# A change to a kernel

A Trainium2 kernel in raw Bass. Each change is traced through the code before it is run; then its result is given, and at the end why.

## The inputs

From the reference program:

~~~python
D_MODEL = 1024
BATCH = 1
SEQ = 1024
DEPTH = 1
N_MIXERS = 2
EPS = 1e-6
ATT_Q_HEADS = 16
ATT_KV_HEADS = 4
ATT_GROUP = ATT_Q_HEADS // ATT_KV_HEADS
ATT_HEAD_DIM = 64
WINDOW = 128
ATT_BLOCK = 128
REL_BUCKETS = 32
REL_MAX_DIST = 128
RET_HEADS = 4
RET_QK_DIM = D_MODEL // RET_HEADS
RET_V_DIM = 2 * RET_QK_DIM
RET_CHUNK = 128
ROPE_BASE = 10000.0
FFN_HIDDEN = -(-8 * D_MODEL // (3 * 256)) * 256
CHUNK = 64
N_MOD = 6
M_HEADS = 4
M_QK_DIM = 128
M_V_DIM = 256
M_QK_WIDTH = M_HEADS * M_QK_DIM
M_V_WIDTH = M_HEADS * M_V_DIM
CONV_WIDTH = 4
A_HEADS = 8
Q_LORA = 384
KV_LORA = 256
QK_NOPE = 128
QK_ROPE = 64
V_HEAD = 128
A_V_WIDTH = A_HEADS * V_HEAD
ROPE_THETA = 10000.0
Q_BLOCK = 128
N_BRANCHES = 2
IN_SIZES = (M_QK_WIDTH, M_QK_WIDTH, M_V_WIDTH, M_V_WIDTH, M_HEADS, M_HEADS,
            Q_LORA, KV_LORA, QK_ROPE, N_BRANCHES * D_MODEL)
D_IN = sum(IN_SIZES)
IN_SPLIT_POINTS = tuple(sum(IN_SIZES[:i + 1]) for i in range(len(IN_SIZES) - 1))
N_GROUPS = 4
def setup_inputs(seed=0):
    out = dict(first_inputs(seed))
    for name, value in second_inputs(seed + 1).items():
        if name != "x":
            out[name + "_2"] = value
    return out
def setup_inputs(seed=0):
    import zlib
    import numpy as np
    out = dict(_drawn_inputs(seed))
    spreads = {}
    factors = {'att_sink': 64.0,
     'mix_norm_pre': 3.931,
     'mix_norm_post': 2.864,
     'ffn_norm_pre': 2.675,
     'ffn_norm_post': 3.423,
     'mod_b_2': 3.458,
     'norm1_g_2': 8.0,
     'conv_b_2': 8.0,
     'igate_b_2': 64.0,
     'fgate_b_2': 7.545,
     'q_norm_g_2': 8.0,
     'kv_norm_g_2': 8.0,
     'w_uq_2': 3.751,
     'norm2_g_2': 5.39,
     'b_group_2': 7.762,
     'b_router_2': 8.0,
     'final_norm_g_2': 7.517}
    for name, (base, spread) in spreads.items():
        noise = np.random.default_rng([zlib.crc32(name.encode()), seed]).standard_normal(out[name].shape)
        drawn = base * np.exp(spread * noise) if base else spread * noise
        out[name] = __import__('jax').numpy.asarray(drawn.astype(out[name].dtype))
    for name, factor in factors.items():
        out[name] = (out[name] * factor).astype(out[name].dtype)
    return out
~~~

## The kernel

This version passes the check below. Parts that the changes do not touch are left out, as marked.

~~~python
from contextlib import ExitStack
import numpy as np
import concourse.bass as bass
from concourse import mybir
F32 = mybir.dt.float32
F32R = mybir.dt.float32r
I32 = mybir.dt.int32
U32 = mybir.dt.uint32
ACT = mybir.ActivationFunctionType
ALU = mybir.AluOpType
AX = mybir.AxisListType
P = 128
D = 1024
KD = D // P
S = 1024
NB = S // P
HALF = 512
EPS = 1e-6
FFN = 2816
KF = FFN // P
KIB = 1024
BASE = 16512
X_AT = BASE
A_AT = X_AT + 32 * KIB
B_AT = A_AT + 64 * KIB
W_AT = B_AT + 64 * KIB
C_AT = W_AT + 24 * KIB
FREE_AT = C_AT + 4 * KIB
# ... lines 29 to 43 left out
    def place(self, name, shape, dt, at):
        return self.nc.alloc_sbuf_tensor_at(name, shape, dt, offset=at)
    def sem(self, name):
        s = self.nc.alloc_semaphore(name=name)
        self.sems.append(s)
        return s
# ... lines 50 to 53 left out
    def weights(self, name, kw, raw_at=None):
        at = W_AT if raw_at else W_AT + 8 * kw
        raw = self.place(name + "_w_raw", [P, 2, kw], F32, raw_at or W_AT)
        hi = self.place(name + "_w_hi", [P, 2, kw], F32R, at)
        lo = self.place(name + "_w_lo", [P, 2, kw], F32R, at + 8 * kw)
# ... lines 59 to 64 left out
    def __init__(self, chip, name, w_dram, kw, hi, lo, raw=None):
        self.chip, self.w_dram, self.hi, self.lo = chip, w_dram, hi, lo
        self.raw = chip.place(name + "_first_raw", [P, kw], F32, FREE_AT + 5 * KIB)[:] if raw is None else raw
        self.arrived, self.hi_made = chip.sem(name + "_arrived"), chip.sem(name + "_first_hi")
# ... lines 69 to 80 left out
    EARLY = 6
    def __init__(self, chip, name, w_dram, w, halves, early=EARLY):
        self.early = early
        self.nc, self.w_dram, self.halves = chip.nc, w_dram, halves
        self.raw, self.hi, self.lo = (t[:, 0, :] for t in w)
        self.arrived, self.hi_made, self.lo_made = (chip.sem(f"{name}_next_{x}") for x in ("arrived", "hi_made", "lo_made"))
    def on_sp(self, sp):
        sp.dma_start(self.raw, self.w_dram[0, :, :]).then_inc(self.arrived, 16)
    def on_act(self, act):
        self.halves.round(range(0, 1))
        act.wait_ge(self.arrived, 16)
        self.nc.scalar.copy(self.hi, self.raw).then_inc(self.hi_made, 1)
        self.halves.round(range(1, self.early))
# ... lines 94 to 100 left out
    def __init__(self, chip, name, w_dram, cond_at, mod_at, places, cols=384, slots=1):
        self.chip, self.w_dram, self.cond_at, self.mod_at, self.COLS, self.slots = chip, w_dram, cond_at, mod_at, cols, slots
# ... lines 103 to 108 left out
        self.w_in = [chip.sem(f"{name}_w_in{u}") for u in range(slots)]
# ... lines 110 to 118 left out
        for w, part in zip(self.w, (slice(0, cut), slice(cut, KD * self.COLS))):
# ... lines 120 to 169 left out
    root, done = (chip.sem(f"{name}_{s}") for s in ("root", "done"))
    sums = chip.psum[:, bank:bank + n // HALF, :].rearrange("p h t -> p (h t)")
# ... lines 172 to 175 left out
    def on_act(act):
        act.wait_ge(summed, 1)
        nc.scalar.activation(out[:], sums, ACT.Sqrt, scale=1.0 / width, bias=chip.eps[:, 0:1]).then_inc(root, 1)
    return on_dve, on_act
def norm_modulate(chip, name, xs, n_k, n, load_x=None, update=None, gain=None, scale_col=None, shift_col=None,
# ... lines 181 to 183 left out
    ring = [chip.place(f"{name}_ring{u}", [P, n], F32, W_AT + 4 * u * KIB) for u in range(4)]
    tt = [chip.place(f"{name}_t{u}", [P, n], F32, at) for u, at in
          enumerate((FREE_AT + 5 * KIB, FREE_AT + 9 * KIB, W_AT + 16 * KIB, W_AT + 20 * KIB))]
    rstd = chip.place(f"{name}_rstd", [P, n], F32, FREE_AT)
    coef = chip.place(name + "_coef", [P, KD], F32, FREE_AT + 13 * KIB + 128)
    q = {s: chip.sem(f"{name}_{s}") for s in ("x_sent", "coef", "square", "paired", "used", "summed", "t", "full_a", "full_d",
                                               "hi", "lo")}
    x_in = [chip.sem(f"{name}_x_in{u}") for u in range(4)]
# ... lines 192 to 194 left out
        y_summed, x_new = chip.sem(name + "_y_summed"), chip.sem(name + "_x_new")
# ... lines 196 to 205 left out
        engine.tensor_tensor(lo[:, k, :], full(k), hi[:, k, :].bitcast(F32), ALU.subtract).then_inc(q["lo"], 1)
# ... lines 207 to 210 left out
    with nc.Block() as block:
# ... lines 212 to 270 left out
        def _(dve):
# ... lines 272 to 305 left out
            for k in range(n_k + 2):
                if k < n_k:
# ... lines 308 to 311 left out
                    if k % 2 == 1:
                        dve.wait_ge(q["t"], n_t)
                        free_ring(dve, k)
                        if scale_col is not None:
# ... lines 316 to 318 left out
                            nc.vector.tensor_scalar(full(k), tt[k % 4][:], coef[:, k:k + 1], None, ALU.mult).then_inc(q["full_d"], 1)
                if whole is None and 2 <= k and k - 2 < n_k:
# ... lines 321 to 334 stand in the diff
    two_early = halves is not None and halves.splits
    own_first = two_early and halves.pair
    second_early = halves is not None and halves.between is not None
    def sums(u):
        return chip.psum[:, 2 * u:2 * u + nh, :].rearrange("p h t -> p (h t)")
    n_pairs = (n_m + 1) // 2
    tail = chunks * (n_m - 2 * (n_pairs - 1))
    def pairs(engine, body, unroll=False):
# ... lines 343 to 352 left out
    with nc.Block() as block:
        @block.sync
        def _(sp):
            if ready:
                sp.sem_inc(w_in[0], 16)
            if "sp" in start:
                start["sp"](sp)
            def load(s, slot):
                sp.wait_ge(hi_made, s + 1)
                sp.wait_ge(lo_made, s + 1)
                sp.dma_start(w_raw[:, slot, :], w_dram[ds(s), :, :].rearrange("m p n -> p (m n)")).then_inc(w_in[slot], 16)
            def body(j, is_last, steps):
                for v in range(steps):
                    load(per * j + v, v % 2)
# ... lines 367 to 385 stand in the diff
                pairs(sp, body)
            if ahead:
                ahead.end_sp(sp)
            if following:
                sp.wait_ge(hi_made, per * (n_pairs - 1) + tail + 1)
                sp.wait_ge(lo_made, per * (n_pairs - 1) + tail + 1)
                following.on_sp(sp)
# ... lines 393 to 395 left out
        def _(act):
            def split(slot, s, arrived):
                act.wait_ge(w_in[slot], arrived)
                act.wait_ge(used, s + 1)
                nc.scalar.copy(w_hi[:, slot, :], w_raw[:, slot, :]).then_inc(hi_made, 1)
            if halves and halves.splits:
                halves.on_act(act, lambda slot=0: split(slot, slot, 16))
            else:
                if not ready:
                    split(0, 0, 16)
                if halves:
                    halves.on_act(act, (lambda: split(1, 1, 16)) if second_early else None)
# ... lines 408 to 423 left out
            if ahead:
                act.wait_ge(lo_made, per * (n_pairs - 1) + tail + 2)
# ... lines 426 to 429 left out
        def _(pool):
            if "pool" in start:
                start["pool"](pool)
            def body(j, is_last, steps, first=False):
                for v in range(steps):
# ... lines 435 to 442 left out
                    for part in range(parts):
                        cols = slice(part * width, (part + 1) * width)
                        last = nc.gpsimd.tensor_tensor(w_lo[:, v % 2, cols], w_raw[:, v % 2, cols], w_hi[:, v % 2, cols].bitcast(F32),
# ... lines 446 to 480 left out
        def _(pe):
# ... lines 482 to 486 left out
            def body(j, is_last, steps, first=False):
                for v in range(steps):
# ... lines 489 to 501 left out
                    mm.then_inc(used, 1)
# ... lines 503 to 511 left out
            elif halves:
                body(0, False, per, first=True)
                with pe.Fori(1, n_pairs - 1) as j:
                    body(j, False, per)
                body(n_pairs - 1, True, tail)
            else:
                pairs(pe, body, unroll)
            if "pe" in end:
                end["pe"](pe)
# ... lines 521 to 527 stand in the diff
    squared, added, copied, coef_made = (chip.sem(f"{name}_{x}") for x in ("squared", "added", "copied", "coef_made"))
    x_in = chip.sem(name + "_x_in")
# ... lines 530 to 536 left out
    def end_dve(dve):
        dve.wait_ge(squared, KD + 1)
        dve.wait_ge(added, KD + 1)
# ... lines 540 to 551 left out
    def on_pe(pe, j, u):
        if beside:
            beside.on_pe(pe, j, u)
        if other:
            other.on_pe(pe, 2 * j + u)
    def end_sp(sp):
# ... lines 558 to 567 stand in the diff
        act.wait_ge(used, done)
        act.wait_ge(added, 2 * j + u + 1)
        nc.scalar.activation(sq[u][:], sums, ACT.Square).then_inc(squared, 1)
        if gate_col is None:
            nc.scalar.copy(tile_of(y, 2 * j + u), sums).then_inc(copied, 1)
        elif spill is None:
            nc.scalar.activation(tile_of(y, 2 * j + u), sums, ACT.Identity, scale=coef[:, ds(2 * j + u)]).then_inc(copied, 1)
        else:
            if j >= 1:
                act.wait_ge(y_sent[u], 16 * j)
            nc.scalar.activation(y_ring[u][:], sums, ACT.Identity, scale=coef[:, ds(2 * j + u)]).then_inc(copied, 1)
            act.wait_ge(copied, 2 * j + u + 3)
            act.dma_start(spill[2 * j + u, :, :], y_ring[u][:]).then_inc(y_sent[u], 16)
        if other:
            other.on_act(act, 2 * j + u)
    def start_dve(dve):
        if gate_col is not None:
            nc.vector.tensor_tensor(coef[:], chip.mod[:, gate_col:gate_col + KD], post_gain, ALU.mult).then_inc(coef_made, 1)
        nc.vector.memset(acc[:], 0.0).then_inc(added, 1)
        nc.vector.memset(sq[1][:], 0.0).then_inc(squared, 1)
    def on_dve(dve, j, u, sums, used, done):
        if beside:
            beside.on_dve(nc.vector, j, u)
        if following and 2 * j + u == KD - 1:
            following.on_dve(dve)
        dve.wait_ge(squared, 2 * j + u + 1)
        dve.wait_ge(added, 2 * j + u + 1)
        nc.vector.tensor_tensor(acc[:], acc[:], sq[1 - u][:], ALU.add).then_inc(added, 1)
        if other:
# ... lines 597 to 605 stand in the diff
    FIRST_ORDER = ("gate_a", "gate_b")
    ORDER = ("sum2", "sum1", "sum3", "sum4", "up_b")
    def __init__(self, chip, w_dram, w_out_dram, w_out, y, y_acc, x_dram, g_dram, m2_dram, s0_dram):
        self.chip, self.nc, self.w_dram, self.y, self.y_acc, self.x_dram = chip, chip.nc, w_dram, y, y_acc, x_dram
        self.g_dram, self.m2_dram, self.s0_dram = g_dram, m2_dram, s0_dram
        place = chip.place
# ... lines 612 to 625 left out
        self.sum = {f"sum{n + 1}": place(f"fi_sum{n + 1}", [P, HALF], F32, A_AT + (48 + 2 * n) * KIB) for n in range(4)}
        def two(name, at, step=2):
            return [place(f"fi_{name}{u}", [P, HALF], F32, at + step * u * KIB) for u in range(2)]
        self.m2_out, self.s0_out = two("m2_out", FREE_AT), two("s0_out", FREE_AT + 14 * KIB)
        self.m2 = two("m2", FREE_AT + 12 * KIB)
        self.s0 = [place("fi_s0_0", [P, HALF], F32, A_AT + 62 * KIB), place("fi_s0_1", [P, HALF], F32, FREE_AT + 16 * KIB)]
        self.v, self.w, self.u = two("v", FREE_AT, 6), two("w", FREE_AT + 2 * KIB, 6), two("u", FREE_AT + 4 * KIB, 6)
        self.g = [two("g0_", W_AT + 16 * KIB), two("g1_", W_AT + 20 * KIB)]
        self.rstd_y = place("fi_rstd_y", [P, 2, HALF], F32, FREE_AT + 4 * KIB)
        self.rstd = place("fi_rstd", [P, HALF], F32, FREE_AT + 8 * KIB)
        self.t = two("t", FREE_AT + 10 * KIB)
        self.coef = place("fi_coef", [P, 2, KD], F32, FREE_AT + 18 * KIB)
        self.sq = two("sq", B_AT + 60 * KIB)
        self.sq_sum = place("fi_sq_sum", [P, HALF], F32, B_AT + 58 * KIB)
        self.w_out = w_out
        self.out_raw = place("fi_out_raw", [P, KF // 2 * P], F32, A_AT + 56 * KIB)
        self.w_out_dram = w_out_dram
# ... lines 643 to 648 left out
        self.g_sent = [[chip.sem(f"fi_g{h}_sent{u}") for u in range(2)] for h in range(2)]
    def x(self, k, half):
        return self.chip.x[:, k, half * HALF:(half + 1) * HALF]
# ... lines 652 to 671 left out
    def on_sp(self, sp, early):
# ... lines 673 to 675 left out
        def load(j):
            sp.dma_start(self.raw[j % 2][:].rearrange("p m a n -> p m (a n)"),
                         self.w_dram[2 * j:2 * j + 2, :, :].rearrange("m p n -> p m n")).then_inc(self.raw_in[j % 2], 16)
# ... lines 679 to 684 left out
        def store(h, j):
            sp.wait_ge(q[("g0_made", "g1_made")[h]], j + 1)
            sp.dma_start(self.g_dram[h, j, :, :], self.g[h][j % 2][:]).then_inc(self.g_sent[h][j % 2], 16)
# ... lines 688 to 723 left out
        q, chip, mm_ = self.q, self.chip, self.nc.tensor.matmul
        def product(name, j, rows=False):
# ... lines 726 to 783 left out
        q, nc, chip = self.q, self.nc, self.chip
# ... lines 785 to 908 left out
    def on_dve(self, dve, early):
        q, v, chip = self.q, self.nc.vector, self.chip
# ... lines 911 to 931 left out
            v.tensor_tensor(self.x(k, half), self.x(k, half), self.t[k % 2][:], ALU.add).then_inc(q["x_new"], 1)
# ... lines 933 to 935 left out
            v.tensor_tensor(self.t[k % 2][:], self.x(k, half), self.rstd[:], ALU.mult).then_inc(q["t_made"], 1)
# ... lines 937 to 1020 left out
                    v.tensor_tensor(self.sq_sum[:], self.sq_sum[:], self.sq[k % 2][:], ALU.add).then_inc(q["added"], 1)
# ... lines 1022 to 1034 left out
        for j in range(KF):
            u, more = j % 2, j + 1 < KF
# ... lines 1037 to 1073 left out
            if j >= 2:
                dve.wait_ge(self.g_sent[1][u], 16 * (j // 2))
            v.tensor_tensor(self.g[1][u][:], self.w[u][:], self.u[u][:], ALU.mult).then_inc(q["g1_made"], 1)
            self.ended(dve, "up_b", j)
            dve.wait_ge(q["u3"], j + 1)
            v.tensor_tensor(self.v[u][:], self.result("up_b", j), self.v[u][:], ALU.add).then_inc(q["c21"], 1)
            dve.wait_ge(q["c21"], j + 1)
            dve.wait_ge(self.s0_in[u], 16 * (j // 2) + 16)
            if j >= 2:
                dve.wait_ge(self.g_sent[0][u], 16 * (j // 2))
            v.tensor_tensor(self.g[0][u][:], self.s0[u][:], self.v[u][:], ALU.mult).then_inc(q["g0_made"], 1)
            if more:
                lo("up_b", j + 1)
            if j == 2:
                dve.wait_ge(q["out_hi"], 1)
# ... lines 1089 to 1095 stand in the diff
            def _(sp):
                store = self.on_sp(sp, early)
# ... lines 1098 to 1103 stand in the diff
            @block.tensor
            def _(pe):
                self.on_pe(pe)
            @block.scalar
            def _(act):
                self.on_act(act, early)
# ... lines 1110 to 1112 left out
class LoadTiles:
    def __init__(self, tiles, free, until):
        self.tiles, self.free, self.until = tiles, free, until
    def on_act(self, act, m):
        if 1 <= m <= len(self.tiles.tiles):
            self.tiles.load(act, lambda: act.wait_ge(self.free, self.until), (m - 1,))
# ... lines 1119 to 1122 left out
class UpdateAndNorm:
    def __init__(self, chip, acc, y_dram, gain, scale_col, shift_col, x_dram):
        self.chip, self.acc, self.y_dram, self.gain, self.scale_col, self.shift_col, self.x_dram = \
# ... lines 1126 to 1196 stand in the diff
        elif m == 6:
            dve.wait_ge(self.inverted, 1)
# ... lines 1199 to 1205 stand in the diff
                                self.chip.mod[:, self.shift_col + k:self.shift_col + k + 1], ALU.mult, ALU.add)
    def on_pe(self, pe, m):
# ... lines 1208 to 1210 left out
        elif m == 5:
            pe.wait_ge(self.added, 7)
            self.chip.nc.tensor.matmul(self.chip.psum[:, 5, :], self.chip.ones[:], self.sum[:], start=True, stop=True)\
                .then_inc(self.summed, 1)
class LastNorm:
    splits = True
    pair = True
    between = None
    FIRST = (4, 5, 6, 7, 0, 1, 2, 3)
    def __init__(self, chip, y, y_acc, gain, scale_col, shift_col, hi, lo, x_dram):
        self.chip, self.y, self.y_acc, self.gain, self.scale_col, self.shift_col = chip, y, y_acc, gain, scale_col, shift_col
        self.hi, self.lo, self.x_dram = hi, lo, x_dram
        self.rstd_y = chip.place("ln_rstd_y", [P, HALF], F32, FREE_AT)
        self.rstd = chip.place("ln_rstd", [P, HALF], F32, FREE_AT + 2 * KIB)
# ... lines 1225 to 1232 left out
    def x(self, k, half=1):
        return self.chip.x[:, k, half * HALF:(half + 1) * HALF]
    def part(self, t, k, half):
        return t[:, k, half * HALF:(half + 1) * HALF]
    def first_pair(self, pe, w_hi, w_lo, hi, lo, w_lo_made, used):
        chip, mm_ = self.chip, self.chip.nc.tensor.matmul
# ... lines 1239 to 1245 left out
        def early(steps):
# ... lines 1247 to 1262 left out
    def on_act(self, act, split):
        chip = self.chip
        def early(steps):
# ... lines 1266 to 1292 left out
    def on_dve(self, dve, split_first):
        chip, v = self.chip, self.chip.nc.vector
        def early(steps):
# ... lines 1296 to 1315 left out
        v.reciprocal(self.rstd[:], self.rstd[:]).then_inc(self.inverted, 1)
        early(range(6, KD))
        dve.wait_ge(self.inverted, 2)
        dve.wait_ge(self.coef_made, 1)
        dve.wait_ge(self.x_new, KD)
        for k in range(KD + 1):
            if k < KD:
                if k >= 2:
                    dve.wait_ge(self.full_made, k - 1)
                v.tensor_tensor(self.t[k % 2][:], self.x(k), self.rstd[:], ALU.mult).then_inc(self.t_made, 1)
# ... lines 1326 to 1330 left out
def ffn(chip, w_in_dram, w_out_dram, mod_w_dram, att_y, att_acc, y_dram, x_dram, g_dram, m2_dram, s0_dram):
    w_out = chip.weights_in_turns("ffo", KF // 2 * P, A_AT + 16 * KIB)
    g = [chip.place(f"ff{h}_g", [P, KF, 2, HALF], F32R, A_AT + 32 * KIB) for h in range(2)]
    acc = [chip.place(f"ff{h}_yacc", [P, HALF], F32, FREE_AT + (14 + 2 * h) * KIB) for h in range(2)]
    y = chip.place("ff1_y", [P, KD, HALF], F32, A_AT)
    gate_up = Sevenths(chip, w_in_dram, w_out_dram, w_out, att_y, att_acc, x_dram, g_dram, m2_dram, s0_dram)
    first = TileHalves(chip, "ff0g", g_dram[0], gate_up.g_sent[0],
# ... lines 1338 to 1344 stand in the diff
    def later(half):
# ... lines 1346 to 1359 stand in the diff
BAND = 3 * P
BIG = -8.0e30
def token_major(chip, pe, a_hi, a_lo, w_hi, w_lo, n_k, width, before, summed, bank=0):
# ... lines 1363 to 1371 left out
class BandWeights:
    KW = KD * P
    TILES = 3 * 4
    def __init__(self, chip, w_dram):
        self.nc, self.w_dram = chip.nc, w_dram
        self.raw = chip.place("ba_raw", [P, 2, self.KW], F32, B_AT + 24 * KIB)
        self.hi = [chip.place(f"ba_w_hi{u}", [P, self.KW], F32R, W_AT + 8 * u * KIB) for u in range(2)]
        self.lo = [chip.place(f"ba_w_lo{u}", [P, self.KW], F32R, W_AT + (16 + 4 * u) * KIB) for u in range(2)]
        self.w_in = [chip.sem(f"ba_w_in{u}") for u in range(2)]
        self.hi_made, self.lo_made = chip.sem("ba_hi_made"), chip.sem("ba_lo_made")
    def load(self, sp, s):
        if s >= 2:
            sp.wait_ge(self.lo_made, s - 1)
        sp.dma_start(self.raw[:, s % 2, :], self.w_dram[s, :, :]).then_inc(self.w_in[s % 2], 16)
# ... lines 1386 to 1392 left out
def opening(chip, A, h_hi, h_lo, v, bias, bias_table_dram, weights):
# ... lines 1394 to 1399 left out
    ring = [chip.place(f"op_sq{u}", [P, S], F32, B_AT + (32 + 4 * u) * KIB) for u in range(4)]
    full = [chip.place(f"op_full{u}", [P, S], F32, FREE_AT + 4 * u * KIB) for u in range(2)]
    rstd = chip.place("op_rstd", [P, S], F32, FREE_AT + 8 * KIB)
# ... lines 1403 to 1420 left out
    x_in, sc_in, sh_in = ([chip.sem(f"op_{n}_in{u}") for u in range(4)] for n in ("x", "sc", "sh"))
# ... lines 1422 to 1611 left out
def band_attention(chip, weights, sink_dram, h_hi, h_lo, bias, v, y, ahead):
# ... lines 1613 to 1637 left out
        lo, hi = max(0, n - 1), min(NB, n + 2)
# ... lines 1639 to 1650 left out
    with nc.Block() as block:
# ... lines 1652 to 1751 left out
        def _(pe):
# ... lines 1753 to 1765 left out
            def scores(j):
# ... lines 1767 to 1771 left out
                for i in range(2):
                    rows = slice(i * DH, (i + 1) * DH)
# ... lines 1774 to 1809 left out
class Halves:
    splits = False
    def __init__(self, chip, name, y, hi, lo, n_k, slot=0, first=0, between=None):
        self.between = between
        self.nc, self.y, self.hi, self.lo, self.n_k, self.slot, self.first = chip.nc, y, hi, lo, n_k, slot, first
        self.hi_made, self.lo_made = chip.sem(name + "_hi_made"), chip.sem(name + "_lo_made")
# ... lines 1816 to 1823 left out
    def on_act(self, act, second=None):
        if second:
            self.round(range(self.first, self.between))
            second()
            self.round(range(self.between, self.n_k))
        else:
            self.round(range(self.first, self.n_k))
# ... lines 1831 to 1835 left out
class LateHalves(Halves):
    def __init__(self, chip, name, y, hi, lo, n_k, steps, y_made, slot):
        super().__init__(chip, name, y, hi, lo, n_k, slot, between=5)
        self.steps, self.y_made = steps, y_made
    def on_act(self, act, second=None):
        for k in range(self.n_k):
            if k == self.between:
                second()
                act.wait_ge(self.y_made, 4 * XH + 1)
            self.nc.scalar.copy(self.hi[:, k, :], self.y[:, k, :]).then_inc(self.hi_made, 1)
    def on_dve(self, dve):
        for step in self.steps:
            step(dve, XH - 1, 1)
        super().on_dve(dve)
class TileHalves(Halves):
    def __init__(self, chip, name, g_dram, sent, groups, hi, lo, first, between):
        super().__init__(chip, name, None, hi, lo, KF, first=first, between=between)
        self.g_dram, self.sent = g_dram, sent
        self.tiles = [tiles for tiles, _ in groups]
        self.whole = [chip.place(f"{name}_raw{n}", [P, len(tiles), HALF], F32, at) for n, (tiles, at) in enumerate(groups)]
        self.arrived = [chip.sem(f"{name}_in{n}") for n in range(len(groups))]
        self.place_of = {k: (n, i) for n, tiles in enumerate(self.tiles) for i, k in enumerate(tiles)}
    def raw(self, k):
        n, i = self.place_of[k]
        return self.whole[n][:, i, :]
    def load(self, engine, wait, groups):
        wait()
        for n in groups:
            tiles = self.tiles[n]
            for k in tiles[-2:]:
                engine.wait_ge(self.sent[k % 2], 16 * (k // 2) + 16)
            engine.dma_start(self.whole[n][:], self.g_dram[tiles[0]:tiles[-1] + 1, :, :].rearrange("k p t -> p k t")).then_inc(self.arrived[n], 16)
    def round(self, ks):
        for k in ks:
            self.nc.scalar.wait_ge(self.arrived[self.place_of[k][0]], 16)
            self.nc.scalar.copy(self.hi[:, k, :], self.raw(k)).then_inc(self.hi_made, 1)
    def subtract(self, dve, ks):
        for k in ks:
            dve.wait_ge(self.hi_made, k + 1)
            self.nc.vector.tensor_tensor(self.lo[:, k, :], self.raw(k), self.hi[:, k, :].bitcast(F32),
# ... lines 1876 to 1879 left out
def latents(chip, A, h_hi, h_lo, lat, ckv_hi, ckv_lo, key_hi, key_lo, table, sums, weights, halves, kept):
    nc = chip.nc
    KEY, GATES, CQ = KV_K, KV_K + 1, KV_K + 2
    raw_at = B_AT + 40 * KIB
    sq = {0: chip.place("lat_sq0", [P, S], F32, B_AT + 8 * KIB), 1: chip.place("lat_sq1", [P, S], F32, B_AT + 12 * KIB),
          CQ: sums[0], CQ + 1: chip.place("lat_sq3", [P, S], F32, B_AT + 20 * KIB), CQ + 2: sums[1]}
    rstd = chip.place("ckv_rstd", [P, S], F32, B_AT + 48 * KIB)
# ... lines 1887 to 1891 left out
    def start_act(act):
        act.sem_inc(q["copied"], 2)
        act.dma_start(table[:], A["rope"]).then_inc(q["loaded"], 16)
        act.dma_start(fold[:], A["fold"]).then_inc(q["loaded"], 16)
        weights.load_v(act)
        act.wait_ge(halves.early_lo, KD)
        act.wait_ge(halves.lo_made, KD)
        act.dma_start(kept.dram, h_lo[:].bitcast(F32)).then_inc(kept.sent, 16)
    def on_act(act, j, u, sums, used, done):
# ... lines 1901 to 1964 left out
    def __init__(self, chip, tile):
        self.tile = tile
        self.dram = chip.nc.dram_tensor("h2_lo_kept", [P, KD, S], F32).ap()
        self.sent, self.back = chip.sem("kept_sent"), chip.sem("kept_back")
    def load(self, sp, first, end):
        sp.dma_start(self.tile[:, first:end, :].bitcast(F32), self.dram[:, first:end, :]).then_inc(self.back, 16)
# ... lines 1971 to 1975 left out
        self.hi = chip.place("la_w_hi", [P, self.WN], F32R, W_AT + 4 * KIB)
        self.lo = chip.place("la_w_lo", [P, self.WN], F32R, W_AT + 8 * KIB)
# ... lines 1978 to 1980 left out
        self.w_in, self.hi_made, self.lo_made, self.vw_in, self.vw_hi = \
# ... lines 1982 to 1994 left out
    def load(self, sp, h):
        sp.dma_start(self.raw[:], self.w_dram[ds(h), :, :].rearrange("h p n -> p (h n)")).then_inc(self.w_in, 16)
# ... lines 1997 to 2000 left out
        self.chip, self.w_dram, self.table_dram, self.kept = chip, w_dram, table_dram, kept
        width = 4 * Q_K * P
        self.raw = chip.place("tq_raw", [P, width], F32, A_AT + 14 * KIB)
        self.hi = chip.place("tq_w_hi", [P, width], F32R, A_AT + 20 * KIB)
        self.lo = chip.place("tq_w_lo", [P, width], F32R, A_AT + 26 * KIB)
# ... lines 2006 to 2012 left out
        self.w_in, self.w_hi, self.w_lo, self.table_in, self.projected, self.made, self.hi_made, self.lo_made = \
# ... lines 2014 to 2023 left out
    def store(self, sp, g):
        for r in range(2):
            sp.wait_ge(self.hi_made, 2 * g + r + 1)
            sp.dma_start(self.dram[2 + r, g * P:(g + 1) * P, :], self.part_hi[g][r][:].bitcast(F32)).then_inc(self.stored[g], 16)
        for r in range(2):
            sp.wait_ge(self.lo_made, 2 * g + r + 1)
            sp.dma_start(self.dram[r, g * P:(g + 1) * P, :], self.part_lo[g][r][:].bitcast(F32)).then_inc(self.stored[g], 16)
    def load(self, sp, h, out, arrived):
        for part in range(self.PARTS):
            sp.dma_start(out[part * 32:(part + 1) * 32, :].bitcast(F32), self.dram[part, ds(32 * h, 32), :]).then_inc(arrived, 16)
# ... lines 2034 to 2092 left out
    rstd = chip.place("cq_rstd", [P, S], F32, X_AT + 12 * KIB)
# ... lines 2094 to 2377 left out
    def __init__(self, chip, gates, bias_dram, rows_dram, g_cols, first):
        self.chip, self.gates, self.bias_dram, self.rows_dram, self.g_cols = chip, gates, bias_dram, rows_dram, g_cols
        self.first = first
        self.r = chip.place("gr_rows", [XH, 7, S], F32, X_AT + 4 * KIB)
        self.bias = chip.place("gr_bias", [XH, 2], F32, FREE_AT + 16 * KIB)
        self.g_blocks = chip.place("gr_blocks", [XH * NB, P], F32, FREE_AT + 17 * KIB)
        self.loaded, self.step, self.stored, self.g_in, self.g_turned = \
            (chip.sem("gr_" + s) for s in ("loaded", "step", "stored", "g_in", "g_turned"))
# ... lines 2386 to 2446 left out
    def __init__(self, chip, w_dram):
        self.nc, self.w_dram = chip.nc, w_dram
        self.raw = chip.place("ml_raw", [P, 2, KD * P], F32, X_AT + 4 * KIB)
        self.hi = chip.place("ml_hi", [P, 2, KD * P], F32R, X_AT + 12 * KIB)
        self.lo = chip.place("ml_lo", [P, 2, KD * P], F32R, X_AT + 20 * KIB)
        self.arrived = [chip.sem(f"ml_first_in{m}") for m in range(2)]
        self.hi_made = chip.sem("ml_first_hi")
    def on_sp(self, sp):
        for m in range(2):
            sp.dma_start(self.raw[:, m, :], self.w_dram[m, :, :]).then_inc(self.arrived[m], 16)
    def on_act(self, act):
        for m in range(2):
            act.wait_ge(self.arrived[m], 16)
            self.nc.scalar.copy(self.hi[:, m, :], self.raw[:, m, :]).then_inc(self.hi_made, 1)
# ... lines 2461 to 2484 left out
    later = chip.place("ml_later", [P, P], F32, FREE_AT + 17 * KIB)
# ... lines 2486 to 2494 left out
    w_in = [chip.sem(f"ml_w_in{u}") for u in range(2)]
# ... lines 2496 to 2499 left out
        first = max(c * HALF, j * P)
# ... lines 2501 to 2525 left out
            nc.vector.tensor_tensor(t1[:, i, :], sums_of(i, c), rc[:, 1, :], ALU.mult).then_inc(s_["t_made"], 1)
# ... lines 2527 to 2681 left out
                        nc.vector.tensor_copy(wsum[:, c, :], wt[:, u % 2, :]).then_inc(s_["added"], 1)
# ... lines 2683 to 2818 left out
    def on_sp(sp, j, u):
        m = 2 * j + u
        sp.wait_ge(halves.lo_made, m + 1)
        sp.wait_ge(x_in[u], 16 * j + 16)
        sp.dma_start(tile_of(chip.x, m), load_x[:, ds(m), :].rearrange("p m t -> p (m t)")).then_inc(x_in[u], 16)
    def start_act(act):
        act.sem_inc(summed, 1)
    def on_act(act, j, u, sums, used, done):
        act.wait_ge(added, 2 * j + u + 3)
        act.wait_ge(summed, 2 * j + u + 1)
        nc.scalar.activation(sq[u][:], tile_of(chip.x, 2 * j + u), ACT.Square).then_inc(squared, 1)
# ... lines 2830 to 2846 left out
NE = G * EPG
N_MORE = (TOPK * S - NE) // P
N_BLK = NE + N_MORE
# ... lines 2850 to 3186 left out
def experts_programs(chip, raw, xg, h_tm_dram, sums_dram, more_rows, token_ids, slot_w, weights, in_blk, of_blk, combine):
# ... lines 3188 to 3190 left out
    LAST = N_BLK - 1
# ... lines 3192 to 3530 left out
    def start_act(self, act):
        self.chip.nc.scalar.activation(self.warm[:], self.chip.ones[:, 0:1], ACT.Sqrt)
# ... lines 3533 to 3583 left out
def two_blocks(nc, A):
    with ExitStack() as ctx:
# ... lines 3586 to 3588 left out
        x_mid = nc.dram_tensor("x_mid", [P, KD, S], F32).ap()
# ... lines 3590 to 3759 left out
~~~

## The check

Each version is built for the chip and then run in the instruction-level simulator with its race detector on. The run must end, and the outputs must be finite and agree with the reference within bounds. A version can fail by a data race, a semaphore race, a deadlock, NaN or inf, wrong values, a read of memory that it has not written, or a refusal by the build. The simulator fills memory that was never written with NaN and refuses most reads of bytes that still belong to an earlier tile. The race detector takes semaphore waits and drains, with what follows from them, as order. Queue order serves between TensorE's matmuls and transposes, except in the row-tile case below; on another engine it does not order a compute instruction's write after an earlier compute instruction's read, whatever the distance. It also counts as data races, when nothing orders them, two engines on one PSUM bank and 32-partition quadrant, reads included; two matmuls from different row tiles of one tiling mode into one bank and quadrant; and two Pool instructions in which different Q7 cores both read or both write the same 16 partitions, the cores being counted from each operand's start partition. A wait on an engine's compute instruction covers its earlier compute instructions. Most reads of SBUF or PSUM bytes last written under another tensor's name are refused, padding included.

## Change 1, to the kernel above

~~~diff
--- before.py
+++ after.py
@@ -321,14 +321,14 @@
                     make_lo(nc.vector, k - 2)
 def gemm(chip, name, w_dram, n_m, n_k, hi, lo, n, banks_read, on_act=None, on_dve=None, on_pool=None,
          on_sp=None, on_pe=None, start=None, end=None, chunks=1, raw_at=None, halves=None, unroll=False, w=None, ahead=None,
-         following=None, first_sp=None, second_sp=None):
+         following=None, first_sp=None, second_sp=None, second_in=None):
     nc = chip.nc
     start, end = start or {}, end or {}
     nh = n // HALF
     n_kc = n_k // chunks
     w_raw, w_hi, w_lo = w or chip.weights(name, n_kc * P, raw_at)
     ready = 1 if w else 0
-    w_in = [chip.sem(f"{name}_w_in{u}") for u in range(2)]
+    w_in = [chip.sem(f"{name}_w_in0"), second_in or chip.sem(f"{name}_w_in1")]
     hi_made, lo_made, used = chip.sem(name + "_w_hi_made"), chip.sem(name + "_w_lo_made"), chip.sem(name + "_used")
     first_lo = chip.sem(name + "_first_lo")
     per = 2 * chunks
@@ -367,19 +367,25 @@
                     if on_sp and v % chunks == chunks - 1:
                         on_sp(sp, j, v // chunks)
             def loaded_body():
-                for v in range(1, per):
+                for v in range(2 if second_in else 1, per):
                     load(v, v % 2)
-                    if first_sp and v == 1:
+                    if first_sp and v == 2:
                         first_sp(sp)
                     if on_sp and v // chunks == 1 and v % chunks == 0:
                         on_sp(sp, 0, 0)
-                if on_sp:
-                    on_sp(sp, 0, 1)
-                if second_sp:
-                    second_sp(sp)
+            def body_behind_loaded():
+                for v in range(per):
+                    load(per + v, v % 2)
+                    if on_sp and v == 0:
+                        on_sp(sp, 0, 1)
+                    if second_sp and v % chunks == chunks - 1:
+                        second_sp(sp, v // chunks)
+                    if on_sp and v % chunks == chunks - 1:
+                        on_sp(sp, 1, v // chunks)
             if ready:
                 loaded_body()
-                with sp.Fori(1, n_pairs - 1) as j:
+                body_behind_loaded()
+                with sp.Fori(2, n_pairs - 1) as j:
                     body(j, False, per)
                 body(n_pairs - 1, True, tail)
             else:
@@ -521,7 +527,7 @@
 def tile_of(t, i):
     return t[:, ds(i), :].rearrange("p m t -> p (m t)")
 def project(chip, name, w_dram, n_k, hi, lo, n, y, acc, post_gain, gate_col, chunks=1, raw_at=None, load_x=None, beside=None, halves=None,
-            spill=None, other=None, w=None, unroll=False, first_sp=None, second_sp=None, following=None):
+            spill=None, other=None, w=None, unroll=False, first_sp=None, second_sp=None, second_in=None, following=None):
     nc = chip.nc
     sq = [chip.place(f"{name}_sq{u}", [P, n], F32, FREE_AT + (5 + 4 * u) * KIB) for u in range(2)]
     coef = chip.place(name + "_coef", [P, KD], F32, FREE_AT + 13 * KIB + 256)
@@ -558,10 +564,9 @@
         if load_x is not None:
             sp.dma_start(chip.x[:], load_x).then_inc(x_in, 16)
             sp.wait_ge(x_in, 16)
-    def start_act(act):
-        if gate_col is not None:
+    def on_act(act, j, u, sums, used, done):
+        if gate_col is not None and u == 0 and not (isinstance(j, int) and j > 0):
             act.wait_ge(coef_made, 1)
-    def on_act(act, j, u, sums, used, done):
         if following and 2 * j + u == KD - 1:
             act.wait_ge(used, done - 1)
             following.on_act(act)
@@ -597,9 +602,9 @@
             other.on_dve(dve, 2 * j + u)
     gemm(chip, name, w_dram, KD, n_k, hi, lo, n, lambda pe, j, u: pe.wait_ge(copied, 2 * j + u + 1),
          on_act=on_act, on_dve=on_dve, on_sp=beside and beside.on_sp, on_pe=on_pe,
-         start={"act": start_act, "dve": start_dve, "sp": start_sp, "pe": start_pe},
+         start={"dve": start_dve, "sp": start_sp, "pe": start_pe},
          end={"sp": end_sp, "dve": end_dve, "pe": end_pe, "act": end_act},
-         chunks=chunks, raw_at=raw_at, halves=halves, unroll=unroll or other is not None, w=w, following=following, second_sp=second_sp, first_sp=first_sp)
+         second_in=second_in, chunks=chunks, raw_at=raw_at, halves=halves, unroll=unroll or other is not None, w=w, following=following, second_sp=second_sp, first_sp=first_sp)
 class Sevenths:
     EARLY = 7
     G_AT = A_AT + 32 * KIB
@@ -1089,7 +1094,7 @@
                 v.tensor_tensor(self.w_out[2][:, 0, :], self.out_raw[:], self.w_out[1][:, 0, :].bitcast(F32), ALU.subtract)\
                     .then_inc(q["out_lo"], 1)
     GATE, SCALE, SHIFT = 2 * KD, 32, 24
-    def run(self, early):
+    def run(self, early, second_in):
         q = self.q
         with self.nc.Block() as block:
             @block.sync
@@ -1098,6 +1103,7 @@
                 early.load(sp, lambda: self.ended(sp, "sum2", KF - 1), (1, 2))
                 early.load(sp, lambda: self.ended(sp, "sum1", KF - 1), (3,))
                 early.load(sp, lambda: self.ended(sp, "sum3", KF - 1), (5,))
+                sp.dma_start(self.w_out[0][:, 1, :], self.w_out_dram[1, :, :]).then_inc(second_in, 16)
                 store(1, KF - 1)
                 early.load(sp, lambda: sp.wait_ge(early.lo_made, self.EARLY), (4,))
                 store(0, KF - 1)
@@ -1126,71 +1132,62 @@
             chip, acc, y_dram, gain, scale_col, shift_col, x_dram
         self.rstd = chip.place("un_rstd", [P, HALF], F32, FREE_AT + 2 * KIB)
         self.coef = chip.place("un_coef", [P, KD], F32, FREE_AT + 4 * KIB)
-        self.ring = [chip.place(f"un_ring{u}", [P, HALF], F32, FREE_AT + (7 + 4 * u) * KIB) for u in range(2)]
         self.t = chip.place("un_t", [P, HALF], F32, W_AT + 22 * KIB)
         self.sum = chip.place("un_sum", [P, HALF], F32, FREE_AT + 14 * KIB)
         self.y_summed, self.y_root, self.y_inverted, self.y_scaled, self.x_new, self.squared, self.added, self.summed, self.root, \
-            self.inverted, self.t_made, self.x_sent, self.x_in = \
+            self.inverted, self.t_made, self.x_sent, self.x_in, self.y_in, self.rest_in = \
             (chip.sem("un_" + s) for s in ("y_summed", "y_root", "y_inverted", "y_scaled", "x_new", "squared", "added", "summed", "root",
-                                           "inverted", "t_made", "x_sent", "x_in"))
-        self.y_in = [chip.sem(f"un_y_in{u}") for u in range(2)]
+                                           "inverted", "t_made", "x_sent", "x_in", "y_in", "rest_in"))
     def x(self, k):
         return self.chip.x[:, k, 0:HALF]
-    def load_x(self, sp):
-        sp.dma_start(self.chip.x[:], self.x_dram).then_inc(self.x_in, 16)
-    def load_y(self, act, k):
-        if k >= 2:
-            act.wait_ge(self.y_scaled, k - 1)
-        act.dma_start(self.ring[k % 2][:], self.y_dram[k, :, :]).then_inc(self.y_in[k % 2], 16)
+    def beside(self, k):
+        return self.chip.x[:, k, HALF:S]
+    def load_rows(self, sp, part):
+        rows = slice(4 * part, 4 * part + 4)
+        sp.dma_start(self.chip.x[:, rows, 0:HALF], self.x_dram[:, rows, 0:HALF]).then_inc(self.x_in, 16)
+        sp.dma_start(self.chip.x[:, rows, HALF:S], self.y_dram[rows, :, :].rearrange("k p t -> p k t")).then_inc(self.y_in, 16)
     def on_act(self, act, m):
         if m == 0:
             act.wait_ge(self.y_summed, 1)
             act.activation(self.rstd[:], self.chip.psum[:, 5, :], ACT.Sqrt, scale=1.0 / D, bias=self.chip.eps[:, 0:1]).then_inc(self.y_root, 1)
-            for k in range(2):
-                self.load_y(act, k)
-        elif m == 1:
-            for k in range(2, 6):
-                self.load_y(act, k)
-        elif m == 2:
-            for k in range(6, KD):
-                self.load_y(act, k)
-        elif m <= 4:
-            act.wait_ge(self.x_new, KD)
-            if m == 3:
+        elif m in (3, 4):
+            act.wait_ge(self.x_new, 4 * m - 8)
+            if m == 4:
                 act.dma_start(self.x_dram[:, :, 0:HALF], self.chip.x[:, :, 0:HALF]).then_inc(self.x_sent, 16)
-            for n in (2 * m - 6, 2 * m - 5):
-                if n >= 1:
-                    act.wait_ge(self.added, 2 * n - 1)
-                for u in range(2):
-                    act.activation(self.ring[u][:], self.x(2 * n + u), ACT.Square).then_inc(self.squared, 1)
+            for k in range(4 * m - 12, 4 * m - 8):
+                act.activation(self.beside(k), self.x(k), ACT.Square).then_inc(self.squared, 1)
         elif m == 5:
             act.wait_ge(self.summed, 1)
             act.activation(self.rstd[:], self.chip.psum[:, 5, :], ACT.Sqrt, scale=1.0 / D, bias=self.chip.eps[:, 0:1]).then_inc(self.root, 1)
+        elif m == 6:
+            act.wait_ge(self.added, KD - 1)
+            act.dma_start(self.chip.x[:, :, HALF:S], self.x_dram[:, :, HALF:S]).then_inc(self.rest_in, 16)
+        elif m == 7:
+            act.wait_ge(self.rest_in, 16)
     def on_dve(self, dve, m):
         v = self.chip.nc.vector
         if m == 0:
             v.scalar_tensor_tensor(self.coef[:], self.chip.mod[:, self.scale_col:self.scale_col + KD], 1.0, self.gain, ALU.add, ALU.mult)
             dve.wait_ge(self.y_root, 1)
             v.reciprocal(self.rstd[:], self.rstd[:]).then_inc(self.y_inverted, 1)
-        elif m <= 2:
+        elif m in (2, 3):
             dve.wait_ge(self.y_inverted, 1)
-            dve.wait_ge(self.x_in, 16)
-            for k in range(4 * m - 4, 4 * m):
-                dve.wait_ge(self.y_in[k % 2], 16 * (k // 2 + 1))
+            dve.wait_ge(self.x_in, 16 * (m - 1))
+            dve.wait_ge(self.y_in, 16 * (m - 1))
+            for k in range(4 * m - 8, 4 * m - 4):
                 if k >= 1:
                     dve.wait_ge(self.x_new, k)
-                v.tensor_tensor(self.t[:], self.ring[k % 2][:], self.rstd[:], ALU.mult).then_inc(self.y_scaled, 1)
+                v.tensor_tensor(self.t[:], self.beside(k), self.rstd[:], ALU.mult).then_inc(self.y_scaled, 1)
                 dve.wait_ge(self.y_scaled, k + 1)
                 v.tensor_tensor(self.x(k), self.x(k), self.t[:], ALU.add).then_inc(self.x_new, 1)
-        elif m <= 4:
-            for n in (2 * m - 6, 2 * m - 5):
-                dve.wait_ge(self.squared, 2 * n + 2)
-                if n == 0:
-                    v.tensor_tensor(self.sum[:], self.ring[0][:], self.ring[1][:], ALU.add).then_inc(self.added, 1)
+        elif m == 4:
+            for k in range(1, KD):
+                dve.wait_ge(self.squared, k + 1)
+                if k == 1:
+                    v.tensor_tensor(self.sum[:], self.beside(0), self.beside(1), ALU.add).then_inc(self.added, 1)
                 else:
-                    for u in range(2):
-                        dve.wait_ge(self.added, 2 * n - 1 + u)
-                        v.tensor_tensor(self.sum[:], self.sum[:], self.ring[u][:], ALU.add).then_inc(self.added, 1)
+                    dve.wait_ge(self.added, k - 1)
+                    v.tensor_tensor(self.sum[:], self.sum[:], self.beside(k), ALU.add).then_inc(self.added, 1)
         elif m == 5:
             dve.wait_ge(self.root, 1)
             v.reciprocal(self.rstd[:], self.rstd[:]).then_inc(self.inverted, 1)
@@ -1199,7 +1196,7 @@
             dve.wait_ge(self.x_sent, 16)
             for k in range(KD):
                 v.tensor_tensor(self.x(k), self.x(k), self.rstd[:], ALU.mult).then_inc(self.t_made, 1)
-        else:
+        elif m == 7:
             for k in range(KD):
                 dve.wait_ge(self.t_made, k + 1)
                 v.tensor_scalar(self.x(k), self.x(k), self.coef[:, k:k + 1],
@@ -1338,7 +1335,8 @@
                        ((range(0, 3), A_AT + 56 * KIB), (range(3, 7), A_AT), (range(7, 11), A_AT + 8 * KIB), (range(11, 15), X_AT + 16 * KIB),
                         (range(15, 19), A_AT), (range(19, 21), X_AT + 24 * KIB), (range(21, 22), X_AT + 28 * KIB)),
                        g[0][:, :, 0, :], g[0][:, :, 1, :], first=Sevenths.EARLY, between=11)
-    gate_up.run(first)
+    second_in = chip.sem("ff0o_second_in")
+    gate_up.run(first, second_in)
     second = TileHalves(chip, "ff1g", g_dram[1], gate_up.g_sent[1],
                         ((range(0, 6), X_AT), (range(6, 11), X_AT + 12 * KIB), (range(11, 16), X_AT + 22 * KIB), (range(16, 22), A_AT)),
                         g[1][:, :, 0, :], g[1][:, :, 1, :], first=SECOND_EARLY, between=SECOND_EARLY + 3)
@@ -1346,14 +1344,14 @@
         return LaterModulation(chip, f"ff{half}m", mod_w_dram[8 * half:8 * half + 8, :, :], KD, (6 + 3 * half) * KD,
                                (B_AT + 56 * KIB, A_AT + 27 * KIB))
     project(chip, "ff0o", w_out_dram, KF, g[0][:, :, 0, :], g[0][:, :, 1, :], HALF, None, acc[0], chip.gains[:, 3, :], 40, chunks=2,
-            beside=later(0), spill=y_dram, halves=first, w=w_out, unroll=True, first_sp=lambda sp: first.load(sp, lambda: None, (6,)),
+            beside=later(0), spill=y_dram, halves=first, w=w_out, second_in=second_in, unroll=True, first_sp=lambda sp: first.load(sp, lambda: None, (6,)),
             other=LoadTiles(second, first.lo_made, KF), following=NextProduct(chip, "ff1o", w_out_dram, w_out, second, SECOND_EARLY))
     update = UpdateAndNorm(chip, acc[0], y_dram, chip.gains[:, 4, :], 56, 48, x_dram)
-    def load_x(sp):
+    def load_rows(sp, part):
         sp.wait_ge(second.lo_made, KF)
-        update.load_x(sp)
+        update.load_rows(sp, part)
     project(chip, "ff1o", w_out_dram, KF, g[1][:, :, 0, :], g[1][:, :, 1, :], HALF, y, acc[1], chip.gains[:, 3, :], 40, chunks=2,
-            beside=later(1), other=update, halves=second, w=w_out, unroll=True, second_sp=load_x)
+            beside=later(1), other=update, halves=second, w=w_out, unroll=True, second_sp=load_rows)
     return y, acc[1]
 AH, AG, DH = 16, 4, 64
 HPG = AH // AG
~~~

### Trace

1. The hunks, in order.
 - `gemm`: `w_in[1]` may be the caller's `second_in`. With it, `loaded_body` starts at v = 2 and `first_sp` fires at v = 2. The new `body_behind_loaded` issues loads 4..7 and calls `second_sp(sp, 0)` and `second_sp(sp, 1)`. `Fori` starts at 2.
 - `project`: passes `second_in`. The `coef_made` wait moves from `start_act` into `on_act`.
 - `Sevenths.run`: a DMA of `w_out_dram[1]` into raw slot 1, incrementing `second_in`.
 - `UpdateAndNorm`: the ring is gone. y tiles land in the upper half of `chip.x`, in two `load_rows` parts on single semaphores `x_in` and `y_in`. Squares overwrite those tiles, sums move to m = 4, and the upper half is reloaded at m = 6.
 - `ffn`: creates `second_in`; `load_rows` waits `second.lo_made` at KF.

2. Load counts in `gemm`. KF = 22 and chunks = 2 give n_kc = 11 and per = 4. n_m = 8 gives n_pairs = 4 and tail = 4. With `second_in` the loads are 2, 3, then 4..7, then j = 2 (8..11), then j = 3 (12..15). Without it, 1 is added. All sixteen steps are covered, since step 0 is ready. The `on_sp` calls are (0,0), (0,1), (1,0), (1,1), then the loops, each once.

3. Can `second_in` be met by mixed increments? Step 1 needs 16, from the DMA in `Sevenths`. Load 3 is the next one on slot 1 and waits `hi_made` ≥ 4. The pattern `load(s)` waits s + 1 and `split` waits `used` ≥ s + 1 fits two initial counts, so 4 means that split 1 has passed its wait. Closed by `sp.wait_ge(hi_made, s + 1)`.

4. Raw slot 1 in `Sevenths`. The raw tensor has 2 × 1408 × 4 = 11264 B per partition, 11 KiB. Slot 1's DMA has matching shapes [128, 1408] and the dtypes are F32. Which operand held these bytes up to the end of sum3 is set in left-out lines. The preceding SP command waits for `self.ended(sp, "sum3", KF - 1)`, which looks like the intended guard; nothing printed contradicts it.

5. Could the moved SP commands deadlock? Load 4 needs split 2, so step 0 done. Load 5 needs split 3, so step 1 done. Neither needs `load_rows`. Part 0 goes out behind load 5. Part 1 goes out behind load 7, which needs split 5 and so step 3 done. DVE at m = 2 needs part 0 and at m = 3 needs part 1. ACT at m = 3 needs `x_new` 4 and at m = 4 needs 8, given by DVE at m = 2 and 3. No printed wait runs backwards.

6. The `coef_made` wait. `u == 0 and not (isinstance(j, int) and j > 0)` is true at j = 0, u = 0, ahead of the first activation that reads `coef`. `start_dve` increments it. Later tiles follow on the same engine behind that wait.

7. Overwriting y with squares. At m = 3 ACT waits `x_new` ≥ 4 and writes `beside(0..3)`. DVE read `beside(3)` in an instruction before the fourth `x_new`, so the wait covers it. At m = 4 the value is 8. The sum chain: k = 1 gives `added` 1, k = 2 waits 1, k = 7 waits 6 and gives 7; PE waits 7. `self.t` is rewritten only after `wait_ge(self.x_new, k)`, including k = 4.

8. The reload at m = 6 waits `added` ≥ 7, which covers the last DVE reads of `beside` and, through `squared`, ACT's writes. It touches only columns HALF:S, while the x store reads and writes 0:HALF. ACT waits `rest_in` 16 at m = 7. The upper half is then x again, under `chip.x`'s name.

9. The second tiles' raw buffers overlap `chip.x`. `sp.wait_ge(second.lo_made, KF)` covers DVE's reads, and each of those waited for ACT's copy of that tile. Bytes read later come from `load_rows`: both halves of rows 0..3, then of 4..7.

10. Do the two parts keep their counts apart on `x_in` and `y_in`? Part 0 adds 16 to each; part 1 adds 16 to each of the same semaphores. DVE at m = 2 does `dve.wait_ge(self.x_in, 16 * (m - 1))`, which is 16, and the same on `y_in`. The total of both parts is 32. The question is whether part 1 can be issued before that wait has been met.

11. SP between the parts, in order: `on_sp(1, 0)`, load 6 (waits 7), load 7 (`hi_made` and `lo_made` ≥ 8), then `second.lo_made`, already met. SP never waits on `x_in` or `y_in`. `hi_made` 8 is split 5, which waits for its weights and for `used` ≥ 6, the end of step 3, tile 1. `lo_made` 8 is Pool's subtraction for step 5. Split 5 feeds tile 2's product, so it cannot come after tile 2's evacuation.

12. Could a DVE result tie them? The `x_in` wait stands in `other.on_dve(dve, 2)`, after DVE's own `added` increment for tile 2. ACT's tile 2 work waits `added` ≥ 3, which DVE's accumulation for tile 1 supplies. The first results after the `x_in` wait are `y_scaled` and `x_new`; their readers are DVE and ACT at m ≥ 3. None stands ahead of split 5. `on_sp(1, 0)` of the modulation is left out, but it is called before load 6 and belongs to another object, which does not hold `update`'s semaphores. Its own hand-offs through DVE at tile 2 come from `beside.on_dve`, called first in `on_dve`, before the `x_in` wait.

13. So part 1 can be in flight while the wait for 16 is still open. The Trainium skill's page "DMA: Bandwidth & Descriptors" says that a DMA's increments come from up to 16 engines that finish independently, and that when two in-flight DMAs share one semaphore a wait can be filled by the later one's early completions. Being on one SP queue does not keep part 1's increments behind all of part 0's. Unless an earlier wait of DVE already shows that part 0 has landed, the wait for 16 can be met by a mix, and DVE could then read rows 0..3 before they have landed. The removed code avoided this: `load_y` alternated two semaphores and waited `y_scaled`, and x was one DMA.

14. The ends of the change. DVE's `elif m == 7` keeps m = 1 out of the final scaling, and ACT does nothing at m = 1 and 2. The `x_sent` wait before scaling stays.

15. Weighing. Numbers, addresses and overwrites close. The fault left is one `x_in` and one `y_in` for two DMAs, with the wait for 16 unordered against part 1's increments. It stands on every schedule as a missing order, though in time part 0 would usually land first. A semaphore race is expected to be reported. The remaining doubt is the left-out modulation and `Sevenths` lines.

Verdict before the run: it fails with a semaphore race (chance of passing: 24 in 100).

### Result

The version failed with a data race.

~~~text
RaceCondition: Single-core race (core 0)
WRITE(ffo_w_split_5205) without proper synchronization with prior op READ(fi_g0_1_5257) that updates fi_g0_sent1 to 176, but this WRITE only waited on fi_g0_sent1 >= 160 since its last clear or decrement (16 increments before that are not counted). The prior op is SDMA packets on HWDGE queue of SP (qSPDynamicHW) engines 0,1,2,3,4,5,6,7,8,9,10,11,12,13,14,15 (#192 on engine 0).
Prior Instruction I-5591 :  SP DMACopy wait:S[fi_g0_made]>=22 out=[dt.float32@ff_g_set+1376256:[[512, 128], [1, 512]]] in=[dt.float32@fi_g0_1_5257_set:[[512, 128], [1, 512]]] queue=qSPDynamicHW mode=Copy oob_is_err=True cce_op=AluOpType.bypass single_packet=False ant_dge_precooked=True  update:S[fi_g0_sent1]+=16
Current Instruction I-10262 :  PL TensorTensor out=[dt.float32r@ffo_w_split_5205_set+4576:[[5632, 128], [1, 352]]] in=[dt.float32@ffo_w_raw_5204_set+1760:[[2816, 128], [1, 352]], dt.float32@ffo_w_split_5205_set+3168:[[5632, 128], [1, 352]]] op=AluOpType.subtract 
~~~

## Trying a fix

Pool's subtraction in `gemm` writes `ffo_w_split` at element 4576, 1408 past the high half it reads: slot 1's low half. The split likely starts at `W_AT`; then byte 18304 onward meets `fi_g0_1` at 18 KiB. `store(0, KF - 1)` still reads that tile; it raises `fi_g0_sent1` to 176, and only 160 was awaited. Formerly load 1 followed this store on SP's rings, so its arrival proved the read over. The change puts `sp.dma_start(self.w_out[0][:, 1, :]` ahead of the store. The repair can restore that order; moving the DMA behind the store needs no new wait and keeps it in `Sevenths`. Against step 13's suspicion of `x_in` and `y_in`, each part gets its own semaphore, awaited at 32.

~~~diff
--- before.py
+++ after.py
@@ -1104,8 +1104,8 @@
                 early.load(sp, lambda: self.ended(sp, "sum1", KF - 1), (3,))
                 early.load(sp, lambda: self.ended(sp, "sum3", KF - 1), (5,))
-                sp.dma_start(self.w_out[0][:, 1, :], self.w_out_dram[1, :, :]).then_inc(second_in, 16)
                 store(1, KF - 1)
                 early.load(sp, lambda: sp.wait_ge(early.lo_made, self.EARLY), (4,))
                 store(0, KF - 1)
+                sp.dma_start(self.w_out[0][:, 1, :], self.w_out_dram[1, :, :]).then_inc(second_in, 16)
             @block.tensor
             def _(pe):
@@ -1136,7 +1136,8 @@
         self.sum = chip.place("un_sum", [P, HALF], F32, FREE_AT + 14 * KIB)
         self.y_summed, self.y_root, self.y_inverted, self.y_scaled, self.x_new, self.squared, self.added, self.summed, self.root, \
-            self.inverted, self.t_made, self.x_sent, self.x_in, self.y_in, self.rest_in = \
+            self.inverted, self.t_made, self.x_sent, self.rest_in = \
             (chip.sem("un_" + s) for s in ("y_summed", "y_root", "y_inverted", "y_scaled", "x_new", "squared", "added", "summed", "root",
-                                           "inverted", "t_made", "x_sent", "x_in", "y_in", "rest_in"))
+                                           "inverted", "t_made", "x_sent", "rest_in"))
+        self.rows_in = [chip.sem(f"un_rows_in{u}") for u in range(2)]
     def x(self, k):
         return self.chip.x[:, k, 0:HALF]
@@ -1145,6 +1146,6 @@
     def load_rows(self, sp, part):
         rows = slice(4 * part, 4 * part + 4)
-        sp.dma_start(self.chip.x[:, rows, 0:HALF], self.x_dram[:, rows, 0:HALF]).then_inc(self.x_in, 16)
-        sp.dma_start(self.chip.x[:, rows, HALF:S], self.y_dram[rows, :, :].rearrange("k p t -> p k t")).then_inc(self.y_in, 16)
+        sp.dma_start(self.chip.x[:, rows, 0:HALF], self.x_dram[:, rows, 0:HALF]).then_inc(self.rows_in[part], 16)
+        sp.dma_start(self.chip.x[:, rows, HALF:S], self.y_dram[rows, :, :].rearrange("k p t -> p k t")).then_inc(self.rows_in[part], 16)
     def on_act(self, act, m):
         if m == 0:
@@ -1173,6 +1174,5 @@
         elif m in (2, 3):
             dve.wait_ge(self.y_inverted, 1)
-            dve.wait_ge(self.x_in, 16 * (m - 1))
-            dve.wait_ge(self.y_in, 16 * (m - 1))
+            dve.wait_ge(self.rows_in[m - 2], 32)
             for k in range(4 * m - 8, 4 * m - 4):
                 if k >= 1:
~~~

Both DMAs use all sixteen engines, so on every ring the weight write follows the store's read, and sixteen increments of `second_in` carry that to ACT and Pool. Each part's wait for 32 counts every increment its semaphore receives. The number of semaphores is unchanged, and no wait is added to SP, so a deadlock is unlikely. What remains is the left-out code and the second projection, where the reused upper half of `chip.x` may hide another fault. Chance of passing: 75 in 100.

The patched version passed the check.

The pass confirms that the weight load behind `store(0, KF - 1)` closes the reported race; the patched version was not run on a chip. That is a cure. It gives up issuing the load ahead of the last stores, and keeps it in `Sevenths`. The `rows_in` hunks were not tested alone, and no run reported a fault in `x_in` or `y_in`, so their need is unproven. The split's place at `W_AT` was a guess at left-out lines; the message shows that the split and `fi_g0_1` share bytes, but not at which address.

## Why change 1 failed

The rule is one of ring order: within one queue of one DMA engine, a later packet's write comes after an earlier packet's read. It covers nothing queued in front of that read. Before the change `load(1, 1)` stood behind the store, so its full `w_in[1]` count carried the end of the read to ACT and Pool. `second_in`, whose DMA was queued in front of the store, carried nothing of it, and `first_sp`'s wait guards group 6, not the weight split. A chip could send overwritten bytes to `g_dram`, since no order forbids it; not run.

The trace in hindsight. Step 4 left the gap, though what it says of the destination is not refuted. It tested only the destination of the moved load ("Which operand held these bytes") and never asked what the old load's completion had ordered. The diff prints `store(0, KF - 1)` below the new DMA, `self.g` prints g0 at `W_AT + 16 * KIB`, and the SP order shows the loss. Step 3 checked only how many increments `second_in` receives. Step 15's "Numbers, addresses and overwrites close" was false for the same reason: Pool's overwrite of g0_1 was open. So the shared `x_in` and `y_in` were not "The fault left", and the run reported a data race where step 15 expected a semaphore race.

Steps 10 to 13 chose another fault, which no run reported. Step 13's claim that nothing held part 1 back rested partly on an unprinted `on_sp`, so step 15's certainty of "every schedule" was unfounded. The patched version gives each part its own semaphore, so its pass does not settle the point. The skill's warning about two in-flight DMAs on one semaphore stands; whether it bites here on a chip is not run.

To carry over. When a DMA is moved ahead of another on the same queue, list every buffer whose reuse relied on its completion implying that the earlier DMA had finished reading, including buffers written later from its data, not just its own destination.
